# A change to a kernel

A Trainium2 kernel in raw Bass. Each change is traced through the code before it is run; then its result is given, and at the end why.

## The inputs

From the reference program:

~~~python
D_MODEL = 1024
BATCH = 1
SEQ = 512
DEPTH = 2
DEC_BATCH = 8
DEC_SEQ = 1
PAST_LEN = 4096
PAGE_SIZE = 128
N_BRANCH = 4
BR_WIDTH = D_MODEL // N_BRANCH
HEAD_DIM = 64
N_HEADS = BR_WIDTH // HEAD_DIM
RW_H = N_HEADS
RET_H = N_HEADS
GDN_H = N_HEADS
HG_H = N_HEADS
RW_LORA_W = D_MODEL // 16
RW_LORA_A = D_MODEL // 16
RW_LORA_G = D_MODEL // 8
RW_COLS = 3 * BR_WIDTH + RW_LORA_W + RW_LORA_A + RW_LORA_G
RW_GN_EPS = 64e-5
RET_COLS = 4 * BR_WIDTH
ROPE_BASE = 10000.0
GDN_CONV = 4
GDN_CONV_CH = 3 * BR_WIDTH
GDN_COLS = 4 * BR_WIDTH + 2 * GDN_H
HG_COLS = 4 * BR_WIDTH
GATE_COLS = N_BRANCH * D_MODEL
OFF_RET = RW_COLS
OFF_GDN = OFF_RET + RET_COLS
OFF_HG = OFF_GDN + GDN_COLS
OFF_GATE = OFF_HG + HG_COLS
IN_COLS = OFF_GATE + GATE_COLS
D_FF = ((8 * D_MODEL + 3 * 256 - 1) // (3 * 256)) * 256
CHUNK = 64
NORM_EPS = 1e-6
kernel_name = 'hybrid_rwkv7_retnet_gdn_hgrn2_step'
~~~

The reference program's inputs, by name, type and shape:

~~~text
x_prompt: float32 [1, 512, 1024]
x_sample: float32 [8, 1, 1024]
c_prompt: float32 [1, 1024]
c_sample: float32 [8, 1024]
state_rwkv: float32 [2, 8, 4, 64, 64]
state_rwkv_shift: float32 [2, 8, 1, 1024]
state_ret: float32 [2, 8, 4, 64, 64]
state_gdn: float32 [2, 8, 4, 64, 64]
state_gdn_conv: float32 [2, 8, 3, 768]
state_hgrn: float32 [2, 8, 4, 64, 64]
ada_w: float32 [2, 1024, 6144]
ada_b: float32 [2, 6144]
norm_mix_w: float32 [2, 1024]
w_in: float32 [2, 1024, 8200]
rw_mu: float32 [2, 1024]
rw_w0: float32 [2, 256]
rw_w2: float32 [2, 64, 256]
rw_a0: float32 [2, 256]
rw_a2: float32 [2, 64, 256]
rw_g2: float32 [2, 128, 256]
rw_k_k: float32 [2, 256]
rw_k_a: float32 [2, 256]
rw_r_k: float32 [2, 4, 64]
rw_ln_w: float32 [2, 256]
rw_ln_b: float32 [2, 256]
gdn_conv_w: float32 [2, 4, 768]
gdn_a_log: float32 [2, 4]
gdn_dt_bias: float32 [2, 4]
gdn_norm_w: float32 [2, 64]
hg_lb_logits: float32 [2, 256]
hg_norm_w: float32 [2, 256]
w_branch: float32 [2, 4, 256, 1024]
w_out: float32 [2, 1024, 1024]
norm_ffn_w: float32 [2, 1024]
w_gate_up: float32 [2, 1024, 5632]
w_down: float32 [2, 2816, 1024]
final_norm_w: float32 [1024]
~~~

## The kernel

This version passes the check below. Parts that the changes do not touch are left out, as marked.

~~~python
from contextlib import ExitStack
import numpy as np
import concourse.bass as bass
from concourse import mybir
F32 = mybir.dt.float32
F32R = mybir.dt.float32r
U8 = mybir.dt.uint8
ALU = mybir.AluOpType
ACT = mybir.ActivationFunctionType
AX_X = mybir.AxisListType.X
P128 = 128
D = 1024
KT = D // P128
SEQ, DEC = 512, 8
TT = SEQ + DEC
HALF = TT // 2
DEPTH = 2
HD = 64
# ... lines 19 to 21 left out
NC = SEQ // CH
D_FF = 2816
FT = D_FF // P128
NMOD = 1 + DEC
RING = 4
LEVELS = 7
NEAR = 5
ORDER = [0] + list(range(NEAR, 0, -1)) + [6, 7]
NSLOT = 8
HG, RW, GD, RT = range(4)
# ... lines 32 to 35 left out
    at, out = 0, {}
# ... lines 37 to 40 left out
PARAMS, NPARAM = columns(
# ... lines 42 to 44 left out
CONSTS, NCONST = columns(
# ... lines 46 to 50 left out
N_ADA = 6 * KT
N_ADA_FIRST = 2 * KT
ADA_STEP = 4
ADA_TILES = ADA_STEP // 2
N_COND = ADA_STEP * P128
# ... lines 56 to 62 stand in the diff
          RT: [8, 4, 8]}
PAIR = {HG: [4] * 6, RW: [3, 3, 3, 3, 4, 4],
# ... lines 65 to 69 left out
def plan_layer():
    def gates(n):
        return [("gate", n, m) for m in range(KT)]
# ... lines 73 to 86 stand in the diff
    for n in (HG, RW, GD, RT):
        tasks, stages, given, idle = beside[n], STAGES[n], 0, 0
        for i in range(stages):
            plan.append(("mix", n, i))
            idle += IDLE[n][i]
            now = int(len(tasks) * idle / sum(IDLE[n][:-1]) + 1e-9)
            plan += tasks[given:now]
            given = now
            if n == RW and i in EARLY_AFTER:
                assert ("beta", GD, 0) in tasks[:given]
                plan.append(("mix", EARLY, EARLY_AFTER[i]))
# ... lines 98 to 123 stand in the diff
    held, times = [None] * RING, [0] * RING
    for i in order:
# ... lines 126 to 130 left out
        turn[i] = times[r]
    return order, slot, turn, previous
LOADS, SLOT, TURN, PREVIOUS = loads()
# ... lines 134 to 136 left out
    def next(self, sem):
        self.n[sem.num] = self.n.get(sem.num, 0) + 1
        return self.n[sem.num]
def build(nc, xt, wall, wbranch, wsmall, params, lora, cond, consts, masks, rope, rettab, logits, fnorm, shift,
          convst, states, y_out, pst_out, sst_out, shift_out, conv_out, xsave):
    plan = plan_layer()
    ctx = ExitStack()
    with ctx:
# ... lines 145 to 151 left out
        def placed(name, at, shape, dt=F32):
            return nc.alloc_sbuf_tensor_at(name, shape, dt, offset=region_base + 4 * at)
        ring = placed("ring", 0, [P128, RING, 8, P128])
        ring_lo = placed("ring_lo", 0, [P128, RING, 8, P128], F32R)
        H = placed("H", at_h, [P128, KT, TT])
# ... lines 157 to 166 left out
        w_hi = sb("w_hi", [P128, 2, 8, P128], F32R)
        X = sb("X", [P128, KT, TT])
# ... lines 169 to 171 left out
        wsm = placed("wsm", at_pj + n_h, [P128, 8, 64])
        wsm_hi, wsm_lo = (sb(n, [P128, 8, 64], F32R) for n in ("wsm_hi", "wsm_lo"))
        AB = sb("AB", [64, TT])
        GT = sb("GT", [P128, TT])
        CN = sb("CN", [P128, NCONST])
        MK = sb("MK", [P128, NEAR + 1, BLK], U8)
        PR = sb("PR", [P128, NPARAM])
        LO = sb("LO", [P128, 3, 256])
        CS = sb("CS", [P128, (KT - 1) * NMOD + QUARTER])
        CSK = CS[:, 0:KT * NMOD].rearrange("p (k n) -> p k n", k=KT)
        PICK = sb("PICK", [P128, NMOD])
        MOD = sb("MOD", [P128, N_ADA, NMOD])
# ... lines 184 to 186 left out
        FN = sb("FN", [P128, KT])
        SHI = sb("SHI", [P128, 8, DEC])
        SHO = sb("SHO", [P128, 8, NMOD])
        CVI = sb("CVI", [P128, 6, 3, DEC])
# ... lines 191 to 199 left out
        S = sb("S", [P128, 2, P128])
# ... lines 201 to 218 left out
        mx = ctx.enter_context(nc.psum_tensor("mx", [P128, 4, 512], F32))
        gm = ctx.enter_context(nc.psum_tensor("gm", [P128, 2, 2, 512], F32))
# ... lines 221 to 231 left out
        def cst(name):
            a, n = CONSTS[name]
            return CN[:, a:a + n]
        def par(name, i=0, n=1):
            a = PARAMS[name][0]
            return PR[:, a + i:a + i + n]
# ... lines 238 to 241 left out
        def h2(x):
            return x.rearrange("p (h i) -> p h i", h=2)
# ... lines 244 to 267 left out
        AD_FIRST = [room[:, j, 0:N_COND] for room in (WK[:, 6], WK[:, 7]) for j in range(2)]
# ... lines 269 to 273 left out
        layer_sems = {}
        for name in ["weights_used", "wb_loaded0", "wb_loaded1", "gemm_done", "evac0", "evac1", "gate_used", "gate_ready",
# ... lines 276 to 282 stand in the diff
        weights_used, wb_loaded = s["weights_used"], [s["wb_loaded0"], s["wb_loaded1"]]
        gemm_done, evac = s["gemm_done"], [s["evac0"], s["evac1"]]
        gate_used, gate_ready = s["gate_used"], s["gate_ready"]
        mix_done_v, mix_done_a = s["mix_done_v"], s["mix_done_a"]
        operands_v, operands_a = s["operands_v"], s["operands_a"]
        for_scalar, for_vector = s["for_scalar"], s["for_vector"]
        vector_step, scalar_step = s["vector_step"], s["scalar_step"]
        small_loaded, state_free, state_loaded = s["small_loaded"], s["state_free"], s["state_loaded"]
        store_ready, stored, rope_loaded = s["store_ready"], s["stored"], s["rope_loaded"]
        branch_ready, x_ready = s["branch_ready"], s["x_ready"]
# ... lines 293 to 326 stand in the diff
                    step(dve.tensor_tensor(top, top, LG[:, l, :], ALU.max))
                for l in range(DEPTH):
                    step(dve.tensor_tensor(LE[:, l, :], LG[:, l, :], top, ALU.subtract))
                dve.wait_ge(init_act, 2)
# ... lines 331 to 341 left out
                for b in range(0, CH, BLK):
                    r = slice(b, b + BLK)
# ... lines 344 to 372 stand in the diff
                large_count += 1
                if kind == "ada":
# ... lines 375 to 378 left out
                if kind == "gate":
# ... lines 380 to 385 stand in the diff
            for i in range(FT):
                end = 8 * i + 8
                if end % FT:
                    shared += 1
# ... lines 390 to 397 stand in the diff
                if kind in ("proj", "gate", "ada"):
                    consumer += [x] * (ADA_TILES if kind == "ada" else 1)
            mixing = len(at)
            room_after, latest = {}, -1
            for i in LOADS:
                if PREVIOUS[i] is not None and PREVIOUS[i] < len(consumer):
                    latest = max(latest, consumer[PREVIOUS[i]])
                room_after[i] = latest
# ... lines 406 to 412 stand in the diff
                    pool_sums[at.index(x)] = (m, products)
            def wait_for_tile(engine, j):
                i = splits[j][0]
                engine.wait_ge(ring_full[SLOT[i]], 16 * TURN[i])
                if j >= 2:
# ... lines 418 to 430 stand in the diff
                    while i in LOADS[loaded[0]:]:
                        x = LOADS[loaded[0]]
# ... lines 433 to 444 stand in the diff
                        for _ in range(ADA_TILES):
# ... lines 446 to 450 left out
                    if kind == "gate" and m % 2:
                        if b >= 2:
                            sp.wait_ge(gemm_done, wb_last[b - 2])
# ... lines 454 to 488 stand in the diff
                used = [0, 0]
                def operands(most=FILL, sem=operands_v):
                    fill(most)
                    pe.wait_ge(sem, count.next(sem))
                def ring_tile():
                    i = used[0]
                    used[0] += 1
                    pe.wait_ge(ring_full[SLOT[i]], 16 * TURN[i])
# ... lines 497 to 545 left out
                def ada(m):
                    k0 = KT // 2 * (m // ADA_TILES % 2)
                    out = bank()
                    for k in range(0, KT // 2, 2):
                        w = ring_tile().rearrange("p (j a) m -> p j (a m)", j=2)
                        for j in range(2):
                            c = (k + j) % 4 * QUARTER
                            ins = pe.matmul(out[c:c + QUARTER, 0, :], CS[:, NMOD * (k0 + k + j):NMOD * (k0 + k + j) + QUARTER], w[:, j, :], start=True,
                                            stop=True)
                            if j:
                                ins.then_inc(gemm_done if k + j == KT // 2 - 1 else weights_used, 1)
                            yield
                            yield
                def turn(rooms, m):
                    out = bank()
                    for j in range(ADA_STEP):
                        for h in range(2):
                            ins = pe.matmul(out[:, 0, NMOD * j:NMOD * (j + 1)],
                                            rooms[(m // ADA_TILES + h) % len(rooms)][:, P128 * j:P128 * (j + 1)],
                                            PICK[:, :], start=h == 0, stop=h == 1)
                        yield
                    ins.then_inc(gemm_done, 1)
# ... lines 568 to 576 left out
                    current[0] = {"proj": lambda: large(H_parts, due=h_tile if first else None), "beta": beta,
                                  "gate": lambda: gate(n, m), "ada": lambda: ada(m), "turn": lambda: turn(AD[n], m)}[kind]()
# ... lines 579 to 603 left out
                def feature_sums():
                    for hf in range(2):
                        ins = pe.matmul(mx[:, hf, 0:HALF], cst("ones"), H[:, 0, HALF * hf:HALF * (hf + 1)],
                                        start=True, stop=True)
                    ins.then_inc(mix_done_a, 1)
# ... lines 609 to 873 left out
                def retention():
# ... lines 875 to 882 left out
                    for cp in range(2):
                        operands()
                        scores(0, cp, pj(RT, 1), pj(RT, 0)).then_inc(mix_done_v, 1)
                        yield
                        for ci in range(2):
                            chunk(RT, 2 * cp + ci, WK[:, 2], None)
# ... lines 889 to 900 stand in the diff
                for kind, n, m in plan[1:]:
# ... lines 902 to 907 left out
                for m in range(KT):
                    for _ in large(MG_parts, due=None if m else (lambda k: pe.wait_ge(x_ready, k + 1))):
# ... lines 910 to 917 left out
                for m in range(KT):
                    out = bank()
                    for f in range(FT):
# ... lines 921 to 929 left out
                        if f == FT - 1:
                            ins.then_inc(gemm_done, 1)
# ... lines 932 to 937 stand in the diff
                g = [0]
                def step(ins, sem=scalar_step):
                    ins.then_inc(sem, 1)
                    act.wait_ge(sem, count.next(sem))
                def from_vector():
                    act.wait_ge(for_scalar, count.next(for_scalar))
                def products():
                    act.wait_ge(mix_done_a, count.next(mix_done_a))
                def rsqrt(out, src, scale, eps, sem=for_vector):
# ... lines 947 to 952 left out
                def skip():
                    g[0] += 1
                def take_modulation(rooms, m):
                    src, done = large_done(N_COND)
                    act.activation(rooms[m // ADA_TILES % len(rooms)], src[:, 0, :], ACT.Copy).then_inc(done, 1)
                def root_mean_square():
                    products()
                    rsqrt(h2(GT[:, :]), mx[:, 0:2, 0:HALF], 1.0 / D, "eps")
                def norm(sh):
                    from_vector()
                    step(act.activation(H_hi[:, :, SEQ:TT], H[:, :, SEQ:TT], ACT.Copy), for_vector)
                    for k in range(KT):
                        from_vector()
                        step(act.activation(H_hi[:, k, 0:SEQ], H[:, k, 0:SEQ], ACT.Identity,
                                            bias=MOD[:, sh + k, 0:1]), for_vector)
                def round_weights():
                    while rounded[0] < len(splits) and rounded[0] not in on_scalar:
                        rounded[0] += 1
                    j = rounded[0]
                    rounded[0] += 1
                    if j < len(splits):
                        wait_for_tile(act, j)
                        act.activation(w_hi[:, j % 2], ring[:, SLOT[splits[j][0]]], ACT.Copy).then_inc(hi_made, 1)
# ... lines 976 to 1165 left out
                def retention():
# ... lines 1167 to 1169 left out
                    for cp in range(2):
                        yield
                        for ci in range(2):
                            take_chunk(2 * cp + ci, WK[:, 6])
# ... lines 1174 to 1186 stand in the diff
                for x, (kind, n, m) in enumerate(plan):
                    if kind == "mix":
# ... lines 1189 to 1193 left out
                    elif kind == "proj":
                        src, done = large_done()
# ... lines 1196 to 1215 left out
                def taken_by_vector(product):
                    act.wait_ge(evac[(product - 1) % 2], (product + 1) // 2)
# ... lines 1218 to 1228 left out
                for f in range(FT):
                    src, _ = large_done()
                    if f:
                        taken_by_vector(g[0] - 2)
                    act.activation(h2(GT[:, :]), src, ACT.Sigmoid).then_inc(gate_ready, 1)
                    g[0] += 1
                    round_weights()
                    if f:
# ... lines 1237 to 1244 stand in the diff
            def _(dve):
                count = Count()
                g = [0]
                tt, ts, stt = dve.tensor_tensor, dve.tensor_scalar, dve.scalar_tensor_tensor
                MUL, ADD, SUB = ALU.mult, ALU.add, ALU.subtract
                p = slice(0, SEQ)
                def step(ins, sem=vector_step):
                    ins.then_inc(sem, 1)
                    dve.wait_ge(sem, count.next(sem))
# ... lines 1254 to 1256 left out
                def from_scalar():
                    dve.wait_ge(for_vector, count.next(for_vector))
# ... lines 1259 to 1264 left out
                def taken(ins, sem):
                    ins.then_inc(sem, 1)
                    dve.wait_ge(sem, (g[0] + 1) // 2)
# ... lines 1268 to 1304 left out
                def projected(n):
                    dve.wait_ge(evac[0], (g[0] + 1) // 2)
                    dve.wait_ge(evac[1], g[0] // 2)
# ... lines 1308 to 1318 stand in the diff
                    for k in range(KT + 1):
                        if k < KT:
                            step(stt(H[:, k, p], X[:, k, p], MOD[:, sc + k, 0:1], GT[:, p], MUL, MUL), for_scalar)
                        from_scalar()
                        if k == 0:
                            step(tt(H_lo[:, :, SEQ:TT], d, H_hi[:, :, SEQ:TT].bitcast(F32), SUB))
                        else:
                            step(stt(H_lo[:, k - 1, p], H[:, k - 1, p], MOD[:, sh + k - 1, 0:1],
                                     H_hi[:, k - 1, p].bitcast(F32), ADD, SUB), operands_v)
# ... lines 1328 to 1332 left out
                            (step if last else issue)(dve.tensor_tensor_scan(out[:, t, cs], cst("ones"),
                                                                             src[:, t, cs], 0.0, MUL, ADD))
# ... lines 1335 to 1711 left out
                def retention():
# ... lines 1713 to 1747 left out
                    yield from samples(RT, WK[:, 6])
# ... lines 1749 to 1754 stand in the diff
                    from_scalar()
                    step(tt(MG_lo[:, m, :], MG[:, m, :], MG_hi[:, m, :].bitcast(F32), SUB), x_ready)
                def residual(m, at):
                    src, done = large_done()
# ... lines 1759 to 1762 left out
                def add_square(k, sem=vector_step):
                    step(tt(H[:, 0, :], H[:, 0, :], H[:, k, :], ADD), sem)
# ... lines 1765 to 1786 stand in the diff
                        next(mixers[n])
# ... lines 1788 to 1791 left out
                    else:
                        g[0] += 1
                        dve.wait_ge(evac[(g[0] - 1) % 2], (g[0] + 1) // 2)
# ... lines 1795 to 1799 left out
                        else:
                            taken(tt(h2(GT[:, :]), src, h2(GT[:, :]), MUL), done)
                            if n == RT:
                                if m == 0:
                                    dve.wait_ge(gate_used, 3 * KT)
                                step(tt(MG[:, m, :], MG[:, m, :], GT[:, :], ADD), gate_used)
# ... lines 1806 to 1811 stand in the diff
                    if m:
                        from_scalar()
                    if m > 1:
# ... lines 1815 to 1821 stand in the diff
                for f in range(FT):
                    src, done = large_done()
# ... lines 1824 to 1826 left out
                        split_inner(f - 1, vector_step)
# ... lines 1828 to 1872 stand in the diff
    def put(name, x):
# ... lines 1874 to 1879 left out
    half = HD // 2
# ... lines 1881 to 1906 left out
    masks = np.zeros((P128, LEVELS + 1, P128), f)
# ... lines 1908 to 1924 left out
def kernel(**inputs):
# ... lines 1926 to 1929 left out
    R = 256
# ... lines 1931 to 1940 left out
    ada = a["ada_w"].reshape(DEPTH, KT // 2, 2, P128, N_ADA // ADA_STEP, N_COND).transpose(0, 4, 1, 3, 2, 5)
    ada = ada.reshape(DEPTH, N_ADA, P128, 8, P128)
    by_mixer = {n: tiled(win[:, :, off[n]:off[n] + 4 * R]) for n in off}
    gates = {n: tiled(win[:, :, off_gate + D * PLACE[n]:off_gate + D * (PLACE[n] + 1)]) for n in off}
    w_out, gu = tiled(a["w_out"]), tiled(a["w_gate_up"])
    down = a["w_down"].reshape(DEPTH, FT, P128, KT, P128).transpose(0, 3, 1, 2, 4)
    down = down.reshape(DEPTH, FT, 8, P128, P128).transpose(0, 1, 3, 2, 4)
    wall = np.empty((DEPTH, N_WALL, P128, 8, P128), f)
    for i, (kind, m) in enumerate(wall_tiles()):
# ... lines 1950 to 1957 left out
    wsmall = np.zeros((DEPTH, P128, 8, 64), f)
    wsmall[..., 0:4], wsmall[..., 32:36] = ab[..., 0:4], ab[..., 4:8]
    params = np.zeros((DEPTH, P128, NPARAM), f)
    def put(name, x):
        at, n = PARAMS[name]
# ... lines 1963 to 1970 left out
    lora = np.zeros((DEPTH, P128, 3, R), f)
    lora[:, 0:64, 0], lora[:, 64:128, 1], lora[:, :, 2] = a["rw_w2"], a["rw_a2"], a["rw_g2"]
    tokens = np.concatenate([a["x_prompt"][0], a["x_sample"][:, 0]], 0)
    cond = np.concatenate([a["c_prompt"], a["c_sample"]], 0)
    consts, masks, rope, rettab = constants()
    shift = np.stack([feature(a["state_rwkv_shift"][l, :, 0]) for l in range(DEPTH)])
    convst = np.stack([feature(a["state_gdn_conv"][l].transpose(1, 0, 2)) for l in range(DEPTH)])
# ... lines 1978 to 1982 left out
    for name, x in (("xt", feature(tokens)), ("wall", wall), ("wbranch", wbranch), ("wsmall", wsmall),
# ... lines 1984 to 1989 left out
        args.append(nc.dram_tensor(name, x.shape, mybir.dt.from_np(x.dtype), kind="ExternalInput").ap())
    outs = [("y", (P128, KT, TT)), ("pst", (DEPTH, 4, P128, 2, HD)), ("sst", (DEPTH, 4, P128, 16, HD)),
            ("shift_new", (DEPTH, P128, 8, NMOD)), ("conv_new", (DEPTH, P128, 6, 3, NMOD))]
    for name, shape in outs:
        args.append(nc.dram_tensor(name, shape, F32, kind="ExternalOutput").ap())
# ... lines 1995 to 2002 left out
    sh = r["shift_new"].transpose(0, 3, 2, 1).reshape(DEPTH, NMOD, 1, D)
# ... lines 2004 to 2006 left out
~~~

## The check

Each version is built for the chip and then run in the instruction-level simulator with its race detector on. The run must end, and the outputs must be finite and agree with the reference within bounds. A version can fail by a data race, a semaphore race, a deadlock, NaN or inf, wrong values, a read of memory that it has not written, or a refusal by the build. The simulator fills memory that was never written with NaN and refuses most reads of bytes that still belong to an earlier tile.

## Change 1, to the kernel above

~~~diff
--- before.py
+++ after.py
@@ -56,7 +56,8 @@
 QUARTER = P128 // 4
 FILL, FILL_SHORT, FILL_CHUNK = 30, 0, 8
 PARTS = (("lo", "hi"), ("hi", "lo"), ("hi", "hi"))
-PARTS_BESIDE = {HG: 4, RW: 2, GD: 0, RT: 2}
+PARTS_BESIDE = {HG: 4, RW: 3, GD: 3, RT: 2}
+GROUPS = list(range(N_ADA_FIRST, N_ADA, ADA_STEP)) + list(range(0, N_ADA_FIRST, ADA_STEP))
 DIAGONAL = 5
 BEFORE = {HG: [12, 8, 8, 8, 8], RW: [7, 11, 7, 12, 10, 10, 8, 8] + [5] * DIAGONAL,
           GD: [10, 10, 8, 8, 4] + [5] * DIAGONAL,
@@ -73,14 +74,15 @@
     def project(n):
         return [("proj", n, m) for m in range(8)] + ([("beta", n, 0)] if n == GD else [])
     def with_modulation(n, tasks):
-        m = N_ADA_FIRST + ADA_STEP * sum(PARTS_BESIDE[x] for x in range(n))
+        group = sum(PARTS_BESIDE[x] for x in range(n))
         first = len(tasks) - 2 * PARTS_BESIDE[n]
         out = tasks[:first]
         for i in range(first, len(tasks), 2):
+            m = GROUPS[group]
             out += [("ada", n, m), tasks[i], ("ada", n, m + ADA_TILES), tasks[i + 1], ("turn", n, m)]
-            m += ADA_STEP
+            group += 1
         return out
-    assert N_ADA_FIRST + sum(PARTS_BESIDE.values()) * ADA_STEP == N_ADA
+    assert sum(PARTS_BESIDE.values()) == len(GROUPS)
     beside = {HG: project(RW), RW: project(GD) + gates(HG), GD: gates(RW) + project(RT), RT: gates(GD)}
     beside = {n: with_modulation(n, tasks) for n, tasks in beside.items()}
     plan = project(HG)
@@ -98,26 +100,37 @@
     return plan + gates(RT)
 def first_modulation():
     out = []
-    for m in range(0, N_ADA_FIRST, 2 * ADA_STEP):
-        out += [("ada", m + j) for j in range(0, 2 * ADA_STEP, ADA_TILES)]
-        out += [("turn", m), ("turn", m + ADA_STEP)]
-    return out
+    for m in range(0, N_ADA_FIRST, ADA_TILES):
+        out.append(("ada", m))
+        if m and m % ADA_STEP == 0:
+            out.append(("turn", m - ADA_STEP))
+    return out + [("turn", N_ADA_FIRST - ADA_STEP)]
 def wall_tiles():
     tiles = [("ada", m) for m in range(N_ADA_FIRST)]
     for kind, n, m in plan_layer():
-        if kind == "ada":
+        if kind == "ada" and m >= N_ADA_FIRST:
             tiles += [("ada", m + j) for j in range(ADA_TILES)]
         if kind in ("proj", "gate"):
             tiles.append((kind, n * 8 + m))
     tiles += [("out", m) for m in range(KT)]
     tiles += [("gu", 2 * f + j) for f in range(FT) for j in range(2)]
     return tiles + [("down", i) for i in range(FT)]
+def wall_uses():
+    uses = []
+    for kind, n, m in plan_layer():
+        if kind == "ada":
+            uses += [("ada", m + j) for j in range(ADA_TILES)]
+        if kind in ("proj", "gate"):
+            uses.append((kind, n * 8 + m))
+    return uses + wall_tiles()[len(uses):]
 N_WALL = len(wall_tiles())
+TILE = {x: i for i, x in enumerate(wall_tiles())}
+USES = wall_uses()
+assert sorted(USES) == sorted(TILE)
 def loads():
-    tiles = wall_tiles()
     order = list(range(N_WALL))
     for i in range(ADA_TILES, N_WALL):
-        if tiles[i][0] != "ada" and tiles[i - 1][0] == "ada":
+        if USES[i][0] != "ada" and USES[i - 1][0] == "ada":
             at = order.index(i)
             order[at - ADA_TILES:at + 1] = [i] + order[at - ADA_TILES:at]
     slot, turn, previous = {}, {}, {}
@@ -276,7 +289,7 @@
                      "mix_done_v", "mix_done_a", "operands_v", "operands_a", "for_scalar", "for_vector",
                      "vector_step", "scalar_step", "small_loaded", "state_free", "state_loaded", "store_ready",
                      "stored", "rope_loaded", "branch_ready", "x_ready", "rows_stored", "rows_ready",
-                     "hi_made", "pool_step", "scores_zeroed", "parts_ready", "beta_split", "x_saved"] + [f"x_loaded{i}" for i in range(KT // 2)
+                     "hi_made", "pool_step", "scores_zeroed", "parts_ready", "beta_split", "x_saved", "coming_loaded"] + [f"x_loaded{i}" for i in range(KT // 2)
                      ] + [f"ring{i}" for i in range(RING)]:
             layer_sems[name] = ctx.enter_context(nc.semaphore(name))
         s = layer_sems
@@ -293,34 +306,93 @@
         rows_ready, rows_stored = s["rows_ready"], s["rows_stored"]
         scores_zeroed = s["scores_zeroed"]
         hi_made, pool_step, parts_ready, beta_split = s["hi_made"], s["pool_step"], s["parts_ready"], s["beta_split"]
+        coming_loaded = s["coming_loaded"]
         x_saved, x_loaded = s["x_saved"], [s[f"x_loaded{i}"] for i in range(KT // 2)]
         ring_full = [s[f"ring{i}"] for i in range(RING)]
         nums = sorted(x.num for x in s.values())
         assert nums == list(range(nums[0], nums[0] + len(nums)))
-        init_loaded, init_step, init_act, final_add, final_act, final_sq, final_sum, final_rs, final_y, y_stored = (
-            ctx.enter_context(nc.semaphore(n)) for n in
-            ("init_loaded", "init_step", "init_act", "final_add", "final_act", "final_sq", "final_sum", "final_rs",
-             "final_y", "y_stored"))
+        (cond_loaded, init_loaded, x_read, init_step, init_act, cond_ready, squares_half, squares_ready, sums_made, root_made,
+         final_y, y_stored) = (ctx.enter_context(nc.semaphore(n)) for n in (
+             "cond_loaded", "init_loaded", "x_read", "init_step", "init_act", "cond_ready", "squares_half", "squares_ready",
+             "sums_made", "root_made", "final_y", "y_stored"))
         LG = WK[:, 0, 0, 0:2 * DEPTH].rearrange("p (l t) -> p l t", l=DEPTH)
         LE = WK[:, 0, 0, 16:16 + 2 * DEPTH].rearrange("p (l t) -> p l t", l=DEPTH)
         CG = WK[:, 1, 0, 0:KT * NMOD].rearrange("p (k n) -> p k n", k=KT)
         CI = WK[:, 2, 0, 0:KT * NMOD].rearrange("p (k n) -> p k n", k=KT)
         top, total = WK[:, 0, 0, 8:10], WK[:, 0, 0, 24:26]
         MKF = SCF[:, 0:(LEVELS + 1) * P128].rearrange("p (l i) -> p l i", l=LEVELS + 1)
+        first = first_modulation()
+        first_use, product, shared = [], 0, 0
+        for kind, _ in first:
+            product += 1
+            if kind == "ada":
+                shared += 1
+                first_use += [(weights_used, shared), (gemm_done, product)]
+        sums_after = first.index(("ada", N_ADA_FIRST - 2 * ADA_TILES))
         with nc.Block() as blk:
             @blk.sync
             def _(sp):
-                for dst, src in ((X[:, :, :], xt), (CN[:, :], consts), (MKF, masks), (CI, cond),
-                                 (LG, logits), (FN[:, :], fnorm)):
-                    sp.dma_start(dst, src).then_inc(init_loaded, 16)
-                sp.wait_ge(init_loaded, 96)
+                for dst, src in ((CI, cond), (CN[:, :], consts)):
+                    sp.dma_start(dst, src).then_inc(cond_loaded, 16)
+                for i in range(N_ADA_FIRST):
+                    if i == RING:
+                        sp.dma_start(X[:, :, :], xt).then_inc(x_read, 16)
+                        for dst, src in ((PR[:, :], params[0]), (MKF, masks), (LG, logits), (FN[:, :], fnorm),
+                                         (LO[:, :, :], lora[0]), (SHI[:, :, :], shift[0]),
+                                         (CVI[:, :, :, :], convst[0])):
+                            sp.dma_start(dst, src).then_inc(init_loaded, 16)
+                    if i >= RING:
+                        sp.wait_ge(*first_use[i - RING])
+                    sp.dma_start(ring[:, i % RING], wall[0, TILE["ada", i]]).then_inc(ring_full[i % RING], 16)
+            @blk.tensor
+            def _(pe):
+                used, products = 0, 0
+                pe.wait_ge(cond_ready, 2)
+                for x, (kind, m) in enumerate(first):
+                    g = products
+                    products += 1
+                    if g >= 2:
+                        pe.wait_ge(evac[g % 2], g // 2)
+                    out = gm[:, g % 2]
+                    if kind == "ada":
+                        for i in range(ADA_TILES):
+                            pe.wait_ge(ring_full[used % RING], 16 * (used // RING + 1))
+                            w = ring[:, used % RING].rearrange("p (j a) m -> p j (a m)", j=2)
+                            used += 1
+                            for j in range(2):
+                                k = KT // 2 * (m // ADA_TILES % 2) + 2 * i + j
+                                c = k % 4 * QUARTER
+                                ins = pe.matmul(out[c:c + QUARTER, 0, :], CS[:, NMOD * k:NMOD * k + QUARTER], w[:, j, :],
+                                                start=True, stop=True)
+                            ins.then_inc((weights_used, gemm_done)[i], 1)
+                    else:
+                        last = first.index(("ada", m + ADA_TILES))
+                        pe.wait_ge(evac[last % 2], last // 2 + 1)
+                        for j in range(ADA_STEP):
+                            for h in range(2):
+                                ins = pe.matmul(out[:, 0, NMOD * j:NMOD * (j + 1)],
+                                                AD_FIRST[(m // ADA_TILES + h) % 4][:, P128 * j:P128 * (j + 1)],
+                                                PICK[:, :], start=h == 0, stop=h == 1)
+                        ins.then_inc(gemm_done, 1)
+                    if x == sums_after:
+                        pe.wait_ge(squares_ready, 1)
+                        for hf in range(2):
+                            ins = pe.matmul(mx[:, hf, 0:HALF], cst("ones"), H[:, 0, HALF * hf:HALF * (hf + 1)],
+                                            start=True, stop=True)
+                        ins.then_inc(sums_made, 1)
             @blk.vector
             def _(dve):
                 count = Count()
                 def step(ins):
                     ins.then_inc(init_step, 1)
                     dve.wait_ge(init_step, count.next(init_step))
-                dve.wait_ge(init_loaded, 96)
+                step(dve.memset(CS[:, :], 0.0))
+                dve.wait_ge(cond_loaded, 32)
+                dve.wait_ge(init_act, 1)
+                dve.tensor_tensor(CSK, CI, CG, ALU.mult).then_inc(cond_ready, 1)
+                dve.tensor_reduce(PICK[:, :], cst("ident").rearrange("p (c n) -> p n c", c=4)[:, 0:NMOD, :], AX_X, ALU.add
+                                  ).then_inc(cond_ready, 1)
+                dve.wait_ge(init_loaded, 7 * 16)
                 step(dve.tensor_copy(MK[0:BLK, 0, :], MKF[0:BLK, LEVELS, 0:BLK]))
                 step(dve.tensor_copy(top, LG[:, 0, :]))
                 for l in range(1, DEPTH):
@@ -344,29 +416,61 @@
                     step(dve.tensor_copy(MK[r, 1:, :], MKF[r, 0:NEAR, r]))
                     if b:
                         step(dve.tensor_copy(MK[r, 0, :], MKF[r, LEVELS, r]))
-                step(dve.memset(CS[:, :], 0.0))
-                step(dve.tensor_tensor(CSK, CI, CG, ALU.mult))
-                step(dve.tensor_reduce(PICK[:, :], cst("ident").rearrange("p (c n) -> p n c", c=4)[:, 0:NMOD, :], AX_X, ALU.add))
+                product = 0
+                for kind, m in first:
+                    product += 1
+                    if kind == "turn":
+                        dve.wait_ge(gemm_done, product)
+                        src = gm[:, (product - 1) % 2, 0, 0:ADA_STEP * NMOD]
+                        dve.tensor_tensor(MOD[:, m:m + ADA_STEP, :], src.rearrange("p (m n) -> p m n", n=NMOD),
+                                          par("ada_b", m, ADA_STEP).unsqueeze(2).to_broadcast([P128, ADA_STEP, NMOD]), ALU.add
+                                          ).then_inc(evac[(product - 1) % 2], 1)
+                        dve.wait_ge(evac[(product - 1) % 2], (product + 1) // 2)
+                    if (kind, m) == ("turn", 0):
+                        dve.wait_ge(x_read, 16)
+                        step(dve.tensor_tensor(H[:, 0:4, :], X[:, 0:4, :], X[:, 0:4, :], ALU.mult))
+                        dve.wait_ge(squares_half, 1)
+                        for half in (4, 2):
+                            step(dve.tensor_tensor(H[:, 0:half, :], H[:, 0:half, :], H[:, half:2 * half, :], ALU.add))
+                        dve.tensor_tensor(H[:, 0, :], H[:, 0, :], H[:, 1, :], ALU.add).then_inc(squares_ready, 1)
+                a = MOD[:, KT:2 * KT, :]
+                step(dve.scalar_tensor_tensor(a, a, 1.0, par("norm_mix", 0, KT).unsqueeze(2).to_broadcast([P128, KT, NMOD]),
+                                              ALU.add, ALU.mult))
             @blk.scalar
             def _(act):
-                act.wait_ge(init_loaded, 96)
+                act.wait_ge(cond_loaded, 32)
                 act.activation(CG, CI, ACT.Sigmoid).then_inc(init_act, 1)
-                act.wait_ge(init_step, 2 * DEPTH + 1)
-                act.activation(LE, LE, ACT.Exp).then_inc(init_act, 1)
-        nc.all_engine_barrier()
+                product = 0
+                for x, (kind, m) in enumerate(first):
+                    product += 1
+                    if kind == "ada":
+                        act.wait_ge(gemm_done, product)
+                        act.activation(AD_FIRST[m // ADA_TILES % 4], gm[:, (product - 1) % 2, 0, 0:N_COND], ACT.Copy
+                                       ).then_inc(evac[(product - 1) % 2], 1)
+                    if (kind, m) == ("ada", 0):
+                        act.wait_ge(init_step, 2 * DEPTH + 2)
+                        act.activation(LE, LE, ACT.Exp).then_inc(init_act, 1)
+                    if (kind, m) == ("ada", ADA_TILES):
+                        act.wait_ge(x_read, 16)
+                        act.activation(H[:, 4:, :], X[:, 4:, :], ACT.Square).then_inc(squares_half, 1)
+                    if x == sums_after:
+                        act.wait_ge(sums_made, 1)
+                        act.activation(h2(GT[:, :]), mx[:, 0:2, 0:HALF], ACT.Ln, scale=1.0 / D, bias=cst("eps")
+                                       ).then_inc(root_made, 1)
+                        act.wait_ge(root_made, 1)
+                        act.activation(GT[:, :], GT[:, :], ACT.Exp, scale=-0.5).then_inc(root_made, 1)
+                act.wait_ge(root_made, 2)
+        nc.all_engine_barrier(sems_to_clear=range(nums[0], nums[-1] + 1))
         with nc.Fori(0, DEPTH) as layer:
             blk_cm = nc.Block()
             blk = blk_cm.__enter__()
             def of_layer(x):
                 return x[bass.ds(layer, 1)]
+            def of_coming(x):
+                return x[bass.ds(DEPTH - 1 - layer, 1)]
             last_use, wb_last, large_count, shared = [], [], 0, 0
             def within(n):
                 return [(weights_used, shared + j + 1) for j in range(n)]
-            for kind, _ in first_modulation():
-                large_count += 1
-                if kind == "ada":
-                    last_use += within(ADA_TILES - 1) + [(gemm_done, large_count)]
-                    shared += ADA_TILES - 1
             for kind, n, m in plan:
                 if kind == "mix":
                     continue
@@ -380,6 +484,7 @@
                     large_count += 1
                     if m % 2:
                         wb_last.append(large_count)
+            first_inner = large_count + KT + 1
             for _ in range(KT + 2 * FT):
                 large_count += 1
                 last_use.append((gemm_done, large_count))
@@ -390,8 +495,8 @@
                     last_use.append((weights_used, shared))
                 else:
                     last_use.append((gemm_done, large_count + end // FT))
-            splits = [(i, kind) for i, (kind, _) in enumerate(wall_tiles()) if kind != "ada"]
-            consumer, at = [-1] * N_ADA_FIRST, []
+            splits = [(i, kind) for i, (kind, _) in enumerate(USES) if kind != "ada"]
+            consumer, at = [], []
             for x, (kind, n, m) in enumerate(plan):
                 if kind in ("proj", "gate"):
                     at.append(x)
@@ -406,7 +511,7 @@
             on_scalar = {j for j, (i, _) in enumerate(splits)
                          if j >= mixing + 2 or (j >= 2 and room_after[i] <= at[j - 2])}
             rounds_after = {at[j - 2]: j in on_scalar for j in range(2, mixing + 2)}
-            products, pool_sums = len(first_modulation()), {}
+            products, pool_sums = 0, {}
             for x, (kind, n, m) in enumerate(plan):
                 products += 2 if kind == "gate" else kind != "mix"
                 if kind == "gate" and n in (RW, GD):
@@ -418,13 +523,8 @@
                     engine.wait_ge(*last_use[splits[j - 2][0]])
             @blk.sync
             def _(sp):
-                for dst, src in ((PR[:, :], of_layer(params).rearrange("l p n -> (l p) n")),
-                                 (LO[:, :, :], of_layer(lora).rearrange("l p k n -> (l p) k n")),
-                                 (wsm[:, :, :], of_layer(wsmall).rearrange("l p k n -> (l p) k n")),
-                                 (SHI[:, :, :], of_layer(shift).rearrange("l p k n -> (l p) k n")),
-                                 (CVI[:, :, :, :], of_layer(convst).rearrange("l p k j n -> (l p) k j n"))):
-                    sp.dma_start(dst, src).then_inc(small_loaded, 16)
                 wall_l = of_layer(wall).rearrange("l n p k m -> (l n) p k m")
+                wall_coming = of_coming(wall).rearrange("l n p k m -> (l n) p k m")
                 wb_l = of_layer(wbranch).rearrange("l n p j k m -> (l n) p j k m")
                 loaded = [0]
                 def load_tile(i):
@@ -433,12 +533,14 @@
                         loaded[0] += 1
                         if PREVIOUS[x] is not None:
                             sp.wait_ge(*last_use[PREVIOUS[x]])
-                        sp.dma_start(ring[:, SLOT[x]], wall_l[x]).then_inc(ring_full[SLOT[x]], 16)
+                        tile = TILE[USES[x]]
+                        sp.dma_start(ring[:, SLOT[x]], (wall_coming if tile < N_ADA_FIRST else wall_l)[tile]
+                                     ).then_inc(ring_full[SLOT[x]], 16)
                 i, b = 0, 0
-                for _ in range(N_ADA_FIRST):
-                    load_tile(i)
-                    i += 1
                 for kind, n, m in plan:
+                    if kind == "proj" and (n, m) == (HG, 2):
+                        sp.dma_start(wsm[:, :, :], of_layer(wsmall).rearrange("l p k n -> (l p) k n")
+                                     ).then_inc(small_loaded, 16)
                     if kind == "proj" and (n, m) == (HG, 4):
                         sp.dma_start(xsave, X[:, :, :]).then_inc(x_saved, 16)
                     if kind == "ada":
@@ -454,35 +556,47 @@
                         sp.dma_start(WB[:, b % 2], wb_l[b]).then_inc(wb_loaded[b % 2], 16)
                         b += 1
                 while i < N_WALL:
+                    if USES[i] == ("gu", 2 * RING):
+                        sp.wait_ge(gemm_done, first_inner)
+                        for dst, src in ((PR[:, :], of_coming(params).rearrange("l p n -> (l p) n")),
+                                         (LO[:, :, :], of_coming(lora).rearrange("l p k n -> (l p) k n")),
+                                         (SHI[:, :, :], of_coming(shift).rearrange("l p k n -> (l p) k n")),
+                                         (CVI[:, :, :, :], of_coming(convst).rearrange("l p k j n -> (l p) k j n"))):
+                            sp.dma_start(dst, src).then_inc(coming_loaded, 16)
                     load_tile(i)
                     i += 1
             @blk.gpsimd
             def _(pool):
                 zero = cst("zero").unsqueeze(2).to_broadcast([P128, 8, P128])
+                def split(j):
+                    i = splits[j][0]
+                    wait_for_tile(pool, j)
+                    hi = w_hi[:, j % 2]
+                    made = len([x for x in on_scalar if x <= j])
+                    if j in on_scalar:
+                        pool.wait_ge(hi_made, made)
+                    else:
+                        pool.tensor_tensor(hi, ring[:, SLOT[i]], zero, ALU.add).then_inc(pool_step, 1)
+                        pool.wait_ge(pool_step, j + 1 - made)
+                    for k in (slice(0, 4), slice(4, 8)):
+                        pool.tensor_tensor(ring_lo[:, SLOT[i], k], ring[:, SLOT[i], k], hi[:, k].bitcast(F32), ALU.subtract
+                                           ).then_inc(parts_ready, 1)
                 pool.memset(SCF[:, 0:2048], 0.0).then_inc(scores_zeroed, 1)
-                pool.wait_ge(small_loaded, 80)
+                first_tiles = 2
+                for j in range(first_tiles):
+                    split(j)
+                pool.wait_ge(small_loaded, 16)
                 pool.tensor_tensor(wsm_hi[:, :, :], wsm[:, :, :], zero[:, :, 0:64], ALU.add).then_inc(beta_split, 1)
                 pool.wait_ge(beta_split, 1)
                 pool.tensor_tensor(wsm_lo[:, :, :], wsm[:, :, :], wsm_hi[:, :, :].bitcast(F32), ALU.subtract
                                    ).then_inc(beta_split, 1)
-                scalar_made = 0
-                for j, (i, _) in enumerate(splits):
+                for j in range(first_tiles, len(splits)):
                     for jx in range(max(0, j - 2), j):
-                        if jx in pool_sums and (jx == j - 2 or room_after[i] > at[jx]):
+                        if jx in pool_sums and (jx == j - 2 or room_after[splits[j][0]] > at[jx]):
                             m, product = pool_sums.pop(jx)
                             pool.wait_ge(evac[(product - 1) % 2], (product + 1) // 2)
                             pool.tensor_tensor(MG[:, m, :], MG[:, m, :], GT[:, :], ALU.add).then_inc(gate_used, 1)
-                    wait_for_tile(pool, j)
-                    hi = w_hi[:, j % 2]
-                    if j in on_scalar:
-                        scalar_made += 1
-                        pool.wait_ge(hi_made, scalar_made)
-                    else:
-                        pool.tensor_tensor(hi, ring[:, SLOT[i]], zero, ALU.add).then_inc(pool_step, 1)
-                        pool.wait_ge(pool_step, j + 1 - scalar_made)
-                    for k in (slice(0, 4), slice(4, 8)):
-                        pool.tensor_tensor(ring_lo[:, SLOT[i], k], ring[:, SLOT[i], k], hi[:, k].bitcast(F32), ALU.subtract
-                                           ).then_inc(parts_ready, 1)
+                    split(j)
             @blk.tensor
             def _(pe):
                 count = Count()
@@ -889,12 +1003,6 @@
                             yield
                     yield from samples(RT)
                     yield from rms_out()
-                pe.wait_ge(small_loaded, 80)
-                pe.wait_ge(operands_v, count.next(operands_v))
-                feature_sums()
-                for kind, m in first_modulation():
-                    for _ in ada(m) if kind == "ada" else turn(AD_FIRST, m):
-                        pass
                 finish()
                 may_begin[0] = True
                 mixers = {HG: hgrn(), RW: rwkv(), GD: gdn(), RT: retention()}
@@ -932,6 +1040,8 @@
                         elif i % 8 == 7:
                             ins.then_inc(weights_used, 1)
                         i += 1
+                pe.wait_ge(operands_v, count.next(operands_v))
+                feature_sums()
             @blk.scalar
             def _(act):
                 count = Count()
@@ -1174,13 +1284,8 @@
                             yield
                     yield from samples(RT)
                     yield from rms_out(RT)
-                act.wait_ge(small_loaded, 80)
+                norm(0)
                 step(act.activation(NA[:, :], par("a_log")[0:4], ACT.Exp), for_vector)
-                step(act.activation(H[:, 4:, :], X[:, 4:, :], ACT.Square), for_vector)
-                root_mean_square()
-                for kind, m in first_modulation():
-                    take_modulation(AD_FIRST, m) if kind == "ada" else skip()
-                norm(0)
                 rounded = [0]
                 gates = 0
                 mixers = {HG: hgrn(), RW: rwkv(), GD: gdn(), RT: retention(), EARLY: early()}
@@ -1237,8 +1342,15 @@
                         round_inner(f - 1)
                     round_weights()
                 round_inner(FT - 1)
-                for _ in range(len(splits) - rounded[0]):
-                    round_weights()
+                left = [(8 * (j - len(splits) + FT - 1), -1) for j in range(rounded[0], len(splits))]
+                for _, m in sorted(left + [(FT * (m + 1) + 4, m) for m in range(KT)]):
+                    if m < 0:
+                        round_weights()
+                    else:
+                        g[0] += 1
+                        taken_by_vector(g[0])
+                        step(act.activation(H[:, m, :], X[:, m, :], ACT.Square), for_vector)
+                root_mean_square()
                 act.wait_ge(stored, 4 * 48)
                 act.wait_ge(rows_stored, 32)
             @blk.vector
@@ -1308,11 +1420,11 @@
                     if n:
                         dve.wait_ge(stored, 48 * n)
                     step(dve.memset(S[:, :, :], 0.0), state_free if n in (HG, RT) else vector_step)
-                def norm(w, sc, sh):
+                def scaled(w, sc):
                     a = MOD[:, sc:sc + KT, :]
                     step(stt(a, a, 1.0, par(w, 0, KT).unsqueeze(2).to_broadcast([P128, KT, NMOD]), ADD, MUL))
-                    from_scalar()
-                    d = H[:, :, SEQ:TT]
+                def norm(sc, sh):
+                    a, d = MOD[:, sc:sc + KT, :], H[:, :, SEQ:TT]
                     step(tt(d, X[:, :, SEQ:TT], GT[:, SEQ:TT].unsqueeze(1).to_broadcast([P128, KT, DEC]), MUL))
                     step(tt(d, d, a[:, :, 1:], MUL))
                     step(tt(d, d, MOD[:, sh:sh + KT, 1:], ADD), for_scalar)
@@ -1749,6 +1861,10 @@
                     yield from rms_out(RT, WK[:, 6], None)
                 def modulation(m0, n=ADA_STEP):
                     src, done = large_done()
+                    if m0 < N_ADA_FIRST:
+                        taken(dve.tensor_copy(MOD[:, m0:m0 + n, :], src[:, 0, 0:n * NMOD].rearrange("p (m n) -> p m n", n=NMOD)),
+                              done)
+                        return
                     taken(tt(MOD[:, m0:m0 + n, :], src[:, 0, 0:n * NMOD].rearrange("p (m n) -> p m n", n=NMOD),
                              par("ada_b", m0, n).unsqueeze(2).to_broadcast([P128, n, NMOD]), ADD), done)
                 def split_sum(m):
@@ -1765,22 +1881,11 @@
                 conv = []
                 two_heads = cst("blocks")
                 WR = Y[:, 0, :]
-                dve.wait_ge(small_loaded, 80)
+                norm(KT, 0)
                 step(dve.tensor_copy(lb[:, :], LB[:, bass.ds(layer, 1), :].rearrange("p l t -> p (l t)")))
                 step(ts(lbc[:, :], lb[:, :], -1.0, 1.0, MUL, ADD))
                 from_scalar()
                 step(ts(NA[:, :], NA[:, :], -1.0, None, MUL))
-                step(tt(H[:, 0:4, :], X[:, 0:4, :], X[:, 0:4, :], MUL))
-                from_scalar()
-                step(tt(H[:, 0:4, :], H[:, 0:4, :], H[:, 4:8, :], ADD))
-                step(tt(H[:, 0:2, :], H[:, 0:2, :], H[:, 2:4, :], ADD))
-                add_square(1, operands_v)
-                for kind, m in first_modulation():
-                    if kind == "turn":
-                        modulation(m)
-                    else:
-                        g[0] += 1
-                norm("norm_mix", 8, 0)
                 mixers = {HG: hgrn(), RW: rwkv(), GD: gdn(), RT: retention(), EARLY: early()}
                 for kind, n, m in plan:
                     if kind == "mix":
@@ -1806,6 +1911,7 @@
                                 if m:
                                     split_sum(m - 1)
                 split_sum(KT - 1)
+                scaled("norm_ffn", 4 * KT)
                 for m in range(KT):
                     dve.wait_ge(x_loaded[m // 2], 16)
                     residual(m, 2 * KT)
@@ -1815,7 +1921,8 @@
                         add_square(m - 1)
                 from_scalar()
                 add_square(KT - 1, operands_v)
-                norm("norm_ffn", 4 * KT, 3 * KT)
+                from_scalar()
+                norm(4 * KT, 3 * KT)
                 def split_inner(f, sem):
                     from_scalar()
                     step(tt(AF_lo[:, f, :], AT[:, f % 2, :], AF_hi[:, f, :].bitcast(F32), SUB), sem)
@@ -1828,45 +1935,32 @@
                     src, done = large_done()
                     taken(tt(h2(AT[:, f % 2, :]), src, h2(AT[:, f % 2, :]), MUL), done)
                 split_inner(FT - 1, x_ready)
+                dve.wait_ge(coming_loaded, 64)
+                step(tt(MOD[:, 0:N_ADA_FIRST, :], MOD[:, 0:N_ADA_FIRST, :], par("ada_b", 0, N_ADA_FIRST).unsqueeze(2)
+                        .to_broadcast([P128, N_ADA_FIRST, NMOD]), ADD))
+                scaled("norm_mix", KT)
                 for m in range(KT):
                     residual(m, 5 * KT)
+                    if m:
+                        from_scalar()
+                    if m > 1:
+                        add_square(m - 1)
+                from_scalar()
+                add_square(KT - 1, operands_v)
             blk_cm.__exit__(None, None, None)
             nc.all_engine_barrier(sems_to_clear=range(nums[0], nums[-1] + 1))
         with nc.Block() as blk:
             @blk.vector
             def _(dve):
-                dve.tensor_tensor(H[:, 0:4, :], X[:, 0:4, :], X[:, 0:4, :], ALU.mult).then_inc(final_add, 1)
-                dve.wait_ge(final_act, 1)
-                dve.wait_ge(final_add, 1)
-                for i, half in enumerate((4, 2, 1)):
-                    dve.tensor_tensor(H[:, 0:half, :], H[:, 0:half, :], H[:, half:2 * half, :], ALU.add
-                                      ).then_inc(final_add if half > 1 else final_sq, 1)
-                    if half > 1:
-                        dve.wait_ge(final_add, i + 2)
-                dve.wait_ge(final_rs, 2)
                 for k in range(KT):
                     dve.scalar_tensor_tensor(H[:, k, :], X[:, k, :], FN[:, k:k + 1], GT[:, :], ALU.mult,
                                              ALU.mult).then_inc(final_y, 1)
-            @blk.tensor
-            def _(pe):
-                pe.wait_ge(final_sq, 1)
-                for hf in range(2):
-                    ins = pe.matmul(mx[:, hf, 0:HALF], cst("ones"), H[:, 0, HALF * hf:HALF * (hf + 1)],
-                                    start=True, stop=True)
-                ins.then_inc(final_sum, 1)
-            @blk.scalar
-            def _(act):
-                act.activation(H[:, 4:, :], X[:, 4:, :], ACT.Square).then_inc(final_act, 1)
-                act.wait_ge(final_sum, 1)
-                act.activation(h2(GT[:, :]), mx[:, 0:2, 0:HALF], ACT.Ln, scale=1.0 / D, bias=cst("eps")
-                               ).then_inc(final_rs, 1)
-                act.wait_ge(final_rs, 1)
-                act.activation(GT[:, :], GT[:, :], ACT.Exp, scale=-0.5).then_inc(final_rs, 1)
             @blk.sync
             def _(sp):
-                sp.wait_ge(final_y, KT)
-                sp.dma_start(y_out, H[:, :, :]).then_inc(y_stored, 16)
-                sp.wait_ge(y_stored, 16)
+                for k in range(0, KT, 2):
+                    sp.wait_ge(final_y, k + 2)
+                    sp.dma_start(y_out[:, k:k + 2, :], H[:, k:k + 2, :]).then_inc(y_stored, 16)
+                sp.wait_ge(y_stored, 16 * (KT // 2))
 def constants():
     f = np.float32
     c = np.zeros((P128, NCONST), f)
~~~

### Trace

1. The hunks, in order.
- `PARTS_BESIDE` becomes 4/3/3/2 and `GROUPS` orders the ada groups; `with_modulation` indexes `GROUPS`.
- `first_modulation`, `wall_tiles`, `wall_uses`, `TILE`, `USES`: tile order against use order; `loads()` goes by `USES`.
- New semaphore `coming_loaded`; new init semaphores.
- The init block now loads ring tiles, runs the first modulation on PE/ACT/DVE through `gm`, and makes `GT` through `mx`. The barrier after it clears the layer semaphores.
- In the layer, the counts start at 0; `wsm` is loaded at (HG, 2); PR, LO, SHI and CVI are reloaded near the end from `of_coming`.
- Pool: `split(j)`, with two tiles before `wsm`.
- PE: feature sums move to the layer's end.
- ACT: `norm(0)` comes first; squares of X and `root_mean_square()` come at the end.
- DVE: `scaled` is separated from `norm`; the end loop gains `from_scalar` and `add_square`.
- The final block only scales by `FN` and `GT` and stores in four DMAs.

2. Groups. 48 ada tiles in steps of 4 give 8 groups from 16 and 4 from 0, 12 in all; 4+3+3+2 = 12, so the assert holds. RW has 8+1+8 = 17 tasks and first = 11, so pairs start at 11, 13, 15. GD has 16 tasks, first = 10. RT has 8, first = 4. Is `("beta", GD, 0)` at index 8 still early enough in RW? It stays at index 8 while the list grows to 17+9 = 26, so `given` does not shrink. `AD[GD]` is now indexed, where GD had 0 parts; its definition is among left-out lines and decides nothing here.

3. Tiles. `wall_uses` lists the plan's tiles and then `wall_tiles()[len(uses):]`. Both prefixes hold the same set: 48 ada plus the proj and gate tiles. The sorted assert holds. `last_use` and `consumer` start empty and are filled in plan order, matching `USES` indices. Ring turns restart at 1 after the barrier clear.

4. Init ring. Tile i ≥ 4 waits `first_use[i - 4]`. Ada product 1 gives (weights_used,1) and (gemm_done,1); the next gives (weights_used,2) and (gemm_done,2). Sequence: ada0, ada2, ada4, turn0, ada6, ada8, turn4, and so on, 8 ada and 4 turns, 12 products. PE for product index g waits `evac[g % 2]` ≥ g//2: at g = 2, evac0 ≥ 1; at g = 11, evac1 ≥ 5. Turn 0 at index 3 needs ada(2) at index 1: evac1 ≥ 1. Turn 12 at index 11 needs ada(14) at index 10: evac0 ≥ 6. All are produced by the printed ACT and DVE lines.

5. Could the AD_FIRST rooms be overwritten early? There are four rooms. Ada(8), m//2 = 4, writes room 0, read by turn 0 (product 4). Ada(8) is product 6, and ACT waits gemm_done ≥ 6, after turn 0. This closes.

6. Init ACT/DVE. DVE makes one init_step for the CS memset, one for MK, one for `top`, then max and subtract steps: 1+1+1+1+2 = 6 = 2·DEPTH+2. The Exp wait of 6 is met. ACT first handles ada(0), and the DVE prefix waits on nothing from later products. `init_act` reaches 2. PE at `sums_after` waits `squares_ready`; DVE produces it after turn 0, with `squares_half` made after ada(2). No cycle.

7. Coming loads. They wait gemm_done ≥ first_inner, the first gate/up product. That product follows the FFN norm, hence `scaled("norm_ffn")` and the mixers. Four DMAs give 64 and DVE waits `coming_loaded` 64; full counts mean landed data, as the Trainium skill's DMA page states. Layer 1 reloads layer 0's data, which is harmless. MOD[0:16] is rewritten in GD/RT, well after its readers in `norm`.

8. Pool and `wsm`. Small_loaded 16 comes from one DMA issued before tile 2's load, behind no wait that needs the pool. No cycle. Whether `wsm` overlaps a buffer written by the first two projections rests on left-out layout lines.

9. End of the layer, the two sides of the squares. DVE, for m in 0..7, calls `residual(m, 5 * KT)`, then `if m: from_scalar()`, and for m > 1 `add_square(m - 1)`; after the loop comes `from_scalar()` and `add_square(KT - 1, operands_v)`. That makes 7 + 1 = 8 calls of `dve.wait_ge(for_vector, count.next(for_vector))`. Who makes the 8 increments?

10. The ACT side is `step(act.activation(H[:, m, :], X[:, m, :], ACT.Square))`. ACT's helper is `def step(ins, sem=scalar_step)`, so each square increments `scalar_step` and not `for_vector`. The removed layer-start square read `step(act.activation(H[:, 4:, :], ..., ACT.Square), for_vector)`, paired with DVE's `from_scalar()`. Here the argument is absent.

11. Could other `for_vector` increments fill the gap? In the FFN loop `round_inner` runs for f = 0..21, and `split_inner` takes one `from_scalar` for each of the same 22. `round_weights` signals `hi_made`. `root_mean_square()` ends through `rsqrt(..., sem=for_vector)`, but only after `products()` waits `mix_done_a`. At the layer start, norm's increments match norm's waits, 1 + 8 each, and NA's one matches one. No printed line leaves a surplus.

12. By hand, with `for_vector` at N once DVE has passed `split_inner(21)`. m = 0: the residual is taken; ACT squares m = 0, scalar_step +1. m = 1: the residual is taken, then DVE waits for_vector ≥ N+1. ACT squares m = 1, then at m = 2 waits in `taken_by_vector(g[0])` for a residual that DVE never reaches. PE can fill at most the two `gm` banks, then waits on `evac`; its `feature_sums` needs `operands_v` from DVE. `root_mean_square` needs `mix_done_a` from PE. DVE → ACT → DVE is closed.

13. The final block: each pair of H slices waits final_y k+2, and DVE completes in order. Its four stores are not awaited; this is met only past the hang.

14. Weighing. The left-out items (AD[GD], the placement of H against the inner activations) are possible but unseen. The missing `for_vector` signal blocks layer 0 on every schedule, with no surplus in printed code to lift it. The forecast is that the run stops with DVE, ACT and PE waiting on each other near the end of the first layer.

Verdict before the run: it deadlocks (chance of passing: 5 in 100).

### Result

The version passed the check. It also gave the right result on a Trainium2 chip.

## Why change 1 passed

A near version failed with a data race:

~~~text
RaceCondition: Single-core race (core 0)
WRITE(arena_53) without proper synchronization with prior op READ(arena_53) which is PE instruction #60, but this WRITE is only synchronized with PE instructions through #58.
Prior Instruction I-191 :  PE Matmult out=[dt.float32@gm_set+1024:[[2048, 128], [1, 9]]] in=[dt.float32@PICK_set:[[9, 128], [1, 9]], dt.float32@arena_53_set+7800:[[17536, 128], [1, 128]]] start_tensor_calc=False stop_tensor_calc=True tile_size=(128, 128) tile_position=(0, 0) 
[cut]
~~~

From that version to this one:

~~~diff
--- before.py
+++ after.py
@@ -367,4 +367,6 @@
                             ins.then_inc((weights_used, gemm_done)[i], 1)
                     else:
+                        last = first.index(("ada", m + ADA_TILES))
+                        pe.wait_ge(evac[last % 2], last // 2 + 1)
                         for j in range(ADA_STEP):
                             for h in range(2):
~~~

The riskiest place is the last turn of the new start-up block. `first_modulation()` gives twelve products, and each `turn` reads the rooms of two `ada` products.

For turns 0, 4 and 8 (g = 3, 6, 9), `pe.wait_ge(evac[g % 2], g // 2)` already asks for ACT's copy of the second room. Turn 12 at g = 11 asks only for `evac[1]` ≥ 5, while ada(14) is g = 10 and its copy increments `evac[0]`. The lines `last = first.index(("ada", m + ADA_TILES))` and `pe.wait_ge(evac[last % 2], last // 2 + 1)` add `evac[0]` ≥ 6.

The near version lacks only these two lines. Before turn 12, PE issues 8·4 + 3·8 + 2 = 58 matmuls, so #60 is its second, with j = 0 and h = 1. It reads the room (6 + 1) % 4 = 3, which ada(14) fills. The message agrees: nine columns, `start_tensor_calc=False`, and `gm_set+1024`, the half for odd g. The write is likely ACT's copy, ordered by `gemm_done` only through #58.

The rule, from the message and the code: a reader needs a wait, an explicit drain or a barrier that covers the copy that filled its operand, directly or through another engine's signal. The later handshake also balances: eight ACT squares signal `for_vector` for eight `from_scalar()` calls.

The trace in hindsight. Step 10 went wrong. It quoted `step(act.activation(H[:, m, :], X[:, m, :], ACT.Square))` and said that the argument was absent. The printed line is `step(act.activation(H[:, m, :], X[:, m, :], ACT.Square), for_vector)`. Step 9's eight waits are therefore met by eight increments, one per m. Steps 11, 12 and 14 built a missing signal and a hang on the misquotation; copying the added line in full would have ended the suspicion.

Step 4 did write the decisive numbers, `evac1 ≥ 5` against `evac0 ≥ 6` for turn 12. It closed them with a remark that both are produced, without noting that the ordinary bank wait does not cover ada(14) and that only the added wait on `evac[last % 2]` does. Step 5 tested overwriting of the rooms, not reading before the copy. Step 13 also erred in saying that the four stores are not awaited: the added line `sp.wait_ge(y_stored, 16 * (KT // 2))` waits for all four.

To carry over. When products alternate between two evacuation semaphores, check for every consumer, the last one included, that a wait, an explicit drain or a barrier covers the copy that fills its operand, directly or through another engine's signal, and not only an earlier copy on the other semaphore. Before claiming a missing increment, compare the quotation with the printed line, its semaphore argument included.
